# A change to a kernel

A Trainium2 kernel in raw Bass. Each change is traced through the code before it is run; then its result is given, and at the end why.

## The inputs

From the reference program:

~~~python
D_MODEL = 1024
BATCH = 1
SEQ = 512
DEPTH = 1
D_MIX = 2 * D_MODEL
D_POOL = D_MIX // 2
D_MLSTM = D_MIX - D_POOL
POOL_WINDOWS = (2, 4, 8, 16)
N_POOL_GROUPS = len(POOL_WINDOWS)
POOL_GROUP_DIM = D_POOL // N_POOL_GROUPS
N_HEADS = 4
HEAD_DIM = D_MLSTM // N_HEADS
QKV_BLOCK = 4
N_QKV_BLOCKS = D_MLSTM // QKV_BLOCK
CONV_WIDTH = 5
CHUNK = 128
N_DIRS = 2
EPS = 1e-6
NEG_INF = -1e30
DEPTH_2 = 2
N_MIXERS = 2
HEAD_DIM_2 = 64
ROPE_THETA = 10000.0
NORM_EPS = 1e-6
NSA_HEADS = 16
NSA_KV_HEADS = 4
CMP_LEN = 32
CMP_STRIDE = 16
CMP_HIDDEN = 256
SLC_LEN = 64
SLC_TOPK = 16
WIN_LEN = 512
FORCE_BONUS = 1e4
SLC_Q_CHUNK = 16
NSA_IN_DIM = NSA_HEADS * HEAD_DIM_2 + 6 * NSA_KV_HEADS * HEAD_DIM_2 + 3 * NSA_HEADS
SWA_HEADS = 16
SWA_KV_HEADS = 2
SWA_WINDOW = 128
SWA_IN_DIM = SWA_HEADS * HEAD_DIM_2 + 2 * SWA_KV_HEADS * HEAD_DIM_2
Q_BLOCK = 128
D_FF = 2816
CONV_WIDTH_2 = 3
N_A = (DEPTH_2 + 1) // 2
N_B = DEPTH_2 // 2
_drawn_inputs = setup_inputs
def setup_inputs(seed=0):
    out = dict(first_inputs(seed))
    for name, value in second_inputs(seed + 1).items():
        if name != "x":
            out[name + "_2"] = value
    return out
def setup_inputs(seed=0):
    import zlib
    import numpy as np
    out = dict(_drawn_inputs(seed))
    spreads = {}
    factors = {'conv_b': 3.187,
     'nsa_cmp_pe_2': 6.799,
     'nsa_gate_b_2': 3.787,
     'swa_b_qkv_2': 2.982,
     'swa_sinks_2': 59.28,
     'swa_b_o_2': 23.921,
     'ffn_conv_b_2': 3.977,
     'norm_mix_2': 6.056,
     'norm_ffn_2': 2.712,
     'norm_final_2': 7.768}
    for name, (base, spread) in spreads.items():
        noise = np.random.default_rng([zlib.crc32(name.encode()), seed]).standard_normal(out[name].shape)
        drawn = base * np.exp(spread * noise) if base else spread * noise
        out[name] = __import__('jax').numpy.asarray(drawn.astype(out[name].dtype))
    for name, factor in factors.items():
        out[name] = (out[name] * factor).astype(out[name].dtype)
    return out
~~~

## The kernel

This version passes the check below. Parts that the changes do not touch are left out, as marked.

~~~python
from contextlib import ExitStack
import numpy as np
import concourse.bass as bass
from concourse import mybir
F32 = mybir.dt.float32
F32R = mybir.dt.float32r
BF16 = mybir.dt.bfloat16
ALU = mybir.AluOpType
ACT = mybir.ActivationFunctionType
AX = mybir.AxisListType
P = 128
S = 512
# ... lines 13 to 17 left out
HD = 256
# ... lines 19 to 23 left out
DH = 64
# ... lines 25 to 36 left out
W0, T0, _w, _t = {}, {}, 0, 0
for _name, _n in STAGES:
    W0[_name], T0[_name] = _w, _t
# ... lines 40 to 45 left out
IN_AT = {t: p for p, t in enumerate(IN_ORDER)}
# ... lines 47 to 57 left out
        _last[BANK[-1]] = len(BANK) - 1
EDGES = ["wo_pool", "wo_m", "nsa_o", "gu0", "swa_o", "gu1"]
LAST_TILE = {"wo_pool": KT - 1, "wo_m": KT - 1, "nsa_o": KT - 1, "gu0": 2 * FT - 1, "swa_o": KT - 1, "gu1": 2 * FT - 1}
GATED = ["nsa", "gu0", "swa", "gu1"]
LOW_LAST = [(stage, 1) for stage in GATED] + [("wo_m", 2), ("nsa_o", 2), ("swa", 2), ("swa_o", 2)]
LEFT = [4, 5, 6, 7, 2, 3, 0, 1]
def x_left(stage, k):
    return (KT - 1) * EDGES.index(stage) + k + 1
def last_in_bank(bank, stage, n):
    return max((T0[stage] + j for j in range(n) if BANK[T0[stage] + j] == bank), default=-1)
XST = [("in", 8), ("wo_pool", 8), ("wo_m", 8), ("nsa", 8), ("gu0", 8), ("down0", FT),
       ("swa", 8), ("gu1", 8), ("down1", FT)]
X0, _x = {}, 0
for _name, _n in XST:
    X0[_name] = _x
    _x += _n
COLS, _c = {}, 0
for _name, _n in [("g_in", 8), ("g_out", 8), ("pool_scale", 8), ("conv_w", 40), ("conv_b", 8), ("mh", 8),
                  ("skip", 8), ("b_gates", 1), ("g_mix0", 8), ("g_mix1", 8), ("g_ffn0", 8), ("g_ffn1", 8),
                  ("g_fin", 8), ("b_q", 8), ("b_k", 1), ("b_v", 1), ("b_o", 8), ("fcw0", 3 * FT), ("fcw1", 3 * FT),
                  ("fcb0", FT), ("fcb1", FT), ("pe_k", 32), ("pe_v", 32)]:
    COLS[_name] = _c
    _c += _n
NCOL = _c
NROW = 64
LOW_PARTS = [7, 8, 9, 10]
MERGED = {"nsa_o": 3 * KT, "swa_o": NT * KT + 3 * KT}
MERGED_PARTS = {"nsa_o": (6, 7), "swa_o": (0, 6)}
# ... lines 86 to 93 stand in the diff
    return range(max(i - 1, 0), i + 1) if swa else range(i + 1)
OUT_DVE = 6
class Steps:
    def __init__(self, eng, sem):
        self.eng, self.sem, self.n, self.off = eng, sem, 0, 0
    def mark(self, ins):
        ins.then_inc(self.sem, 1)
        self.n += 1
        return self.n
    def wait(self, n=None):
        self.eng.wait_ge(self.sem, self.off + (self.n if n is None else n))
def build(nc, a):
    with ExitStack() as ctx:
        def sb(name, shape, dt=F32):
            return ctx.enter_context(nc.sbuf_tensor("sb_" + name, shape, dt))
        def sem(name):
            return ctx.enter_context(nc.semaphore(name))
        R = sb("resid", [P, KT, S])
        XH = sb("x_hi", [P, KT, S], F32R)
        XL = sb("x_lo", [P, KT, S], F32R)
        raw = sb("raw", [P, RAW, KT, P])
        WH = sb("w_hi", [P, SPL, KT, P], F32R)
        WL = sb("w_lo", [P, SPL, KT, P], F32R)
        cols = sb("cols", [P, NCOL])
        rows = sb("rows", [P, NROW])
        ident = sb("ident", [P, P])
        ones = sb("ones", [P, P])
        identb = sb("identb", [P, P], BF16)
# ... lines 122 to 125 left out
        PS = ctx.enter_context(nc.psum_tensor("ps", [P, 8, S], F32))
# ... lines 127 to 130 left out
        def carve(at, *shape):
            n = int(np.prod(shape))
            v = arena[:, at:at + n]
# ... lines 134 to 144 left out
        H = carve(o_u, NT, 1024)
# ... lines 146 to 161 left out
        ACOL = carve(o_nm + S, 8, DH)
# ... lines 163 to 177 left out
        VS, VW = carve(o + 10240, NT, NG, DH), carve(o + 11264, NT, NG, DH)
# ... lines 179 to 183 left out
        PE_ = carve(o1 + 8192, 2, 2, S)
        PT_ = carve(o1 + 10240, 2, 2, S)
# ... lines 186 to 189 left out
        WN = carve(o2, 2, 2, P)
# ... lines 191 to 193 left out
        BDV = carve(o2 + 1792, 2, 4, DH)
# ... lines 195 to 207 left out
        four = lambda at: small[:, at:at + 16].rearrange("p (v h r) -> p v h r", h=2, r=2)
        nmr, sums = four(138), four(20)
# ... lines 210 to 228 left out
        freed = sem("freed")
# ... lines 230 to 234 left out
        dve_step = sem("dve_step")
        act_step = sem("act_step")
        normed = sem("normed")
        gained = sem("gained")
        out_d, out_p = sem("out_d"), sem("out_p")
        down_added = sem("down_added")
        bd_ready = sem("bd_ready")
        pool_in = sem("pool_in")
        conv_ready, c_ready, mz_raw, mz_ready = sem("conv_ready"), sem("c_ready"), sem("mz_raw"), sem("mz_ready")
        pooled_ready, sz_ready, pool_mm, yp_ready = sem("pooled_ready"), sem("sz_ready"), sem("pool_mm"), sem("yp_ready")
        k_mm, k_out, vt_mm, vt_out, gate_mm, g16 = (sem(x) for x in ("k_mm", "k_out", "vt_mm", "vt_out", "gate_mm", "g16"))
        qk_mm, qk_out, bdt_ready = sem("qk_mm"), sem("qk_out"), sem("bdt_ready")
        g_placed, f_rest, nm_ready, fm_ready, emt_ready, cols_mm, acol_ready = (
            sem(x) for x in ("g_placed", "f_rest", "nm_ready", "fm_ready", "emt_ready", "cols_mm", "acol_ready"))
        a_ready, yg_ready = sem("a_ready"), sem("yg_ready")
        m_bc, s_mm1, wd_ready, w_exp, p_ready, num_mm, den_ready, fwd_out, bwd_out = (
            sem(x) for x in ("m_bc", "s_mm1", "wd_ready", "w_exp", "p_ready", "num_mm", "den_ready", "fwd_out",
                             "bwd_out"))
        var_ready, hstd, inv_ready, xhat, xhat_last, yt_mm, skip_ready, yc_ready, ym_ready = (
            sem(x) for x in ("var_ready", "hstd", "inv_ready", "xhat", "xhat_last", "yt_mm", "skip_ready", "yc_ready",
                             "ym_ready"))
        kv_ready = sem("kv_ready")
        tok_t, tok_out = sem("tok_t"), sem("tok_out")
        gt_raw, gt_ready = sem("gt_raw"), sem("gt_ready")
        xv_ready = sem("xv_ready")
        xb_ready, hid_mm, hid_ready, cmp_mm, cmp_ready = (
            sem(x) for x in ("xb_ready", "hid_mm", "hid_ready", "cmp_mm", "cmp_ready"))
        cs_mm, cs_arg, cs_exp, cs_norm, cs_t, cs_tout, cs_o, cs_out = (
            sem(x) for x in ("cs_mm", "cs_arg", "cs_exp", "cs_norm", "cs_t", "cs_tout", "cs_o", "cs_out"))
# ... lines 264 to 270 stand in the diff
        ff_conv, ff_silu, mid_ready, down_mm = sem("ff_conv"), sem("ff_silu"), sem("mid_ready"), sem("down_mm")
        out_done = sem("out_done")
        rstd_spread, rstd_copied, sq_pairs = sem("rstd_spread"), sem("rstd_copied"), sem("sq_pairs")
        block = ctx.enter_context(nc.Block())
        def psum(bank, n=S):
            return PS[:, bank, 0:n]
        def xst(name):
            return X0[name]
        @block.sync
        def _(sp):
            def constants():
                for dst, name in ((wqkv, "wqkv"), (bdm, "bdm"), (poolw, "pool_w"),
                                  (invc, "invc"), (wg, "wg"), (ident[:], "ident"), (rows[:], "rows"),
                                  (masks32, "masks"), (cmask32, "cmask"),
                                  *[(place_w[32 * q:32 * q + 16], "place") for q in range(4)]):
                    sp.dma_start(dst, a[name]).then_inc(consts_in, 16)
            sp.dma_start(R[:, 0, :], a["x"][:, 0, :]).then_inc(x_in[0], 16)
            sp.dma_start(raw[:, 0], a["w"][stored(0)]).then_inc(raw_in[0], 16)
            for k in (2, 4, 6, 7):
                sp.dma_start(R[:, k, :], a["x"][:, k, :]).then_inc(x_in[k], 16)
            sp.dma_start(raw[:, 1], a["w"][stored(1)]).then_inc(raw_in[1], 16)
            sp.dma_start(cols[:, KT:], a["cols"][:, KT:]).then_inc(cols_in, 16)
            for w in range(2, RAW):
                sp.dma_start(raw[:, w], a["w"][stored(w)]).then_inc(raw_in[w], 16)
            sp.wait_ge(zero_set, 3)
            constants()
            for w in range(RAW, NW):
                if w == RAW:
# ... lines 299 to 307 left out
        def _(pool):
# ... lines 309 to 311 left out
            step = Steps(pool, o_step)
            def attention_out(stage, units, v0, swa):
# ... lines 314 to 316 left out
                n, groups = (1 if swa else 2), len(units) // (1 if swa else 2)
                for u in range(groups):
                    c, pairs, m, i = units[n * u]
                    t = TO[u % 2][0][:, 0:pairs]
                    at = slice(P * i, P * (i + 1))
                    pool.wait_ge(o_done, v0 + n * u + 1)
                    if not swa:
                        step.mark(nc.gpsimd.tensor_tensor(t, t, CO[:, c:c + pairs, at], ALU.add))
                        pool.wait_ge(o_done, v0 + 2 * u + 2)
                        step.wait()
                        step.mark(nc.gpsimd.tensor_tensor(t, t, TO[u % 2][1][:, 0:pairs], ALU.add))
                        step.wait()
                    for r in range(pairs):
                        step.mark(nc.gpsimd.tensor_copy(XH[:, c + r, at], t[:, r]))
                        step.wait()
                        nc.gpsimd.tensor_tensor(XL[:, c + r, at], t[:, r], XH[:, c + r, at].bitcast(F32), ALU.subtract
                                                ).then_inc(merged, 1)
                    if swa and u in LOW_PARTS:
                        part = LOW_PARTS.index(u)
                        w, ks = W0[stage] + 1, slice(2 * part, 2 * part + 2)
# ... lines 337 to 342 left out
            def gated(js):
                for j in js:
# ... lines 345 to 347 left out
            for w in range(1, NW):
# ... lines 349 to 366 left out
                if w == GATES:
                    nc.gpsimd.tensor_tensor(WH[:, w % SPL, :, DH:DH + 3 * HQ], raw[:, w % RAW, :, 0:3 * HQ],
# ... lines 369 to 378 left out
            for n, k in enumerate(range(OUT_DVE, KT)):
# ... lines 380 to 382 left out
        def _(act):
# ... lines 384 to 404 left out
            def times_gain(ready, gain, behind=None, order=range(KT)):
                for n, k in enumerate(order):
                    if behind and k < KT - 1:
                        act.wait_ge(x_free, x_left(behind, k))
# ... lines 409 to 460 left out
            step.mark(nc.scalar.activation(t[64:128], PS[64:128, 6, :], ACT.Abs))
# ... lines 462 to 471 left out
            def forward_out(h, i):
                n = NT * h + i
                act.wait_ge(den_ready, n + 1)
                nc.scalar.activation(H[:, i, HD * h:HD * (h + 1)], PS[:, 2 * (i % 3), 0:HD], ACT.Copy, scale=dn[:, 2:3]
# ... lines 476 to 480 left out
            def decay(h, j):
                act.wait_ge(wd_ready, 2 * (h + 1))
                for d in range(2):
# ... lines 484 to 490 left out
                    if others[1] > others[0]:
                        nc.scalar.activation(w[:, rest:rest + others[1] - others[0]],
                                             PS[:, 6 + d, others[0]:others[1]], ACT.Exp, bias=bias)
# ... lines 494 to 498 left out
            for h in range(HEADS - 1):
# ... lines 500 to 503 left out
                if h == HEADS - 2:
# ... lines 505 to 507 left out
                    for n in range(12):
                        hh = H[:, n % NT, HD * (n // NT):HD * (n // NT + 1)]
                        nc.scalar.activation(hh, hh, ACT.Identity, scale=rv[:, n:n + 1], bias=mb[:, n:n + 1]).then_inc(xhat, 1)
# ... lines 511 to 533 left out
            def two_squares(k):
                act.wait_ge(freed, T0["wo_m"] + k + 1)
# ... lines 536 to 544 left out
            times_gain(lambda k: (freed, T0["wo_m"] + k + 1), "g_mix0", "wo_m", range(KT - 1))
            two_squares(KT - 2)
            times_gain(lambda k: (freed, T0["wo_m"] + KT), "g_mix0", None, [KT - 1])
# ... lines 548 to 558 left out
            def compressed_tokens(tokens):
                for n in tokens:
                    for hh in range(2):
                        half, to = slice(DH * hh, DH * hh + DH), slice(DH * (n % 2), DH * (n % 2) + DH)
                        tok = VC[half].rearrange("p j (c x) -> p j x c", x=CLEN // 2)
                        out = XB[1][to, n // 2].rearrange("p (j h) c -> p h j c", h=2)
                        nc.scalar.activation(out[:, hh, :, 0:CMP], tok[:, :, n % 16, n // 16:n // 16 + CMP], ACT.Identity,
                                             bias=cols[half, COLS["pe_v"] + n:COLS["pe_v"] + n + 1]).then_inc(xv_ready, 1)
            def hidden(kv, n):
                act.wait_ge(hid_mm, n)
                nc.scalar.activation(HID[kv], PS[:, 2 + kv, 0:2 * P].rearrange("p (a b c) -> p a b c", a=2, b=NG),
                                     ACT.Gelu_apprx_tanh).then_inc(hid_ready, 1)
            for j in range(4, 16):
                high(W0["nsa"] + j + 2)
                if j == 4:
                    act.wait_ge(freed, T0["nsa"] + 2)
# ... lines 575 to 593 left out
            def values_out(n):
                act.wait_ge(tok_t, n + 2)
                g = 2 * (n % 2)
                nc.scalar.copy((VS, VW)[n // 2][:, :, g:g + 2, 0:DH], psum(7).rearrange("p (t g d) -> p t g d", t=NT, d=DH)
# ... lines 598 to 620 left out
            def attention(units, v0, swa, last_query=None):
                def exps(v):
                    c, pairs, m, i = units[v - v0]
                    n = score_columns(i, swa)
                    if v >= 2:
                        act.wait_ge(pt_mm, 2 * (v - 1))
                    for hh in range(2):
                        act.wait_ge(nmax, 2 * v + hh + 1)
                        for r in range(pairs):
                            ins = nc.scalar.activation(PE_[:, v % 2, hh, n * r:n * (r + 1)],
                                                       PS[:, 2 + 2 * (v % 2) + hh, n * r:n * (r + 1)], ACT.Exp, scale=-1.0,
                                                       bias=nmr[:, v % 4, hh, r:r + 1],
                                                       accum_out=sums[:, v % 4, hh, r:r + 1])
                        ins.then_inc(p_exp, 1)
                def evac(v):
                    c, pairs, m, i = units[v - v0]
                    n = P * pairs * len(key_tiles(i, swa))
                    act.wait_ge(pt_mm, 2 * v + 2)
                    if v >= 2:
                        act.wait_ge(o_mm, v - 1)
                    nc.scalar.copy(PT_[:, v % 2, 1, 0:n], psum(7, n)).then_inc(pt_a, 1)
                def copy_weight(v):
                    c, pairs, m, i = units[v - v0]
                    act.wait_ge(o_mm, v + 1)
                    if v >= 2:
                        act.wait_ge(o_done, v - 1)
                    nc.scalar.copy(WB[:, v % 2, 0:pairs], PS[:, v % 2, 2 * P:2 * P + P * pairs].rearrange("p (r q) -> p r q", q=P)
                                   ).then_inc(w_copied, 1)
                last = v0 + len(units)
# ... lines 650 to 654 left out
                for v in range(v0, last):
                    if v + 1 < last:
# ... lines 657 to 665 left out
                copy_weight(last - 1)
            def residual_squares(stage, q):
                done = lambda k: (freed, T0[stage] + k + 1)
# ... lines 669 to 708 left out
            times_gain(lambda k: (freed, T0["nsa_o"] + k + 1), "g_ffn0", "nsa_o")
# ... lines 710 to 722 left out
            def add_bias(j):
                if j in (0, 9):
                    act.wait_ge(freed, T0["swa"] + j + 1)
                    b, bias = TB[:, j // 9], col("b_v") if j == 0 else col("b_q", 7)
                else:
                    act.wait_ge(q_scaled, j)
                    b, bias = psum(BANK[T0["swa"] + j]), col("b_k") if j == 1 else col("b_q", j - 2)
# ... lines 730 to 737 left out
            values = psum(7).rearrange("p (t g d) -> p t g d", t=NT, d=DH)
            nc.scalar.copy(VS[:, :, 0:2, 0:DH], values).then_inc(tok_out, 1)
            act.wait_ge(sink_ready, 1)
            nc.scalar.activation(VW[:, :, 0:2, 0:DH], values, ACT.Copy, scale=but_first).then_inc(tok_out, 1)
# ... lines 742 to 752 left out
            times_gain(lambda k: (freed, T0["swa_o"] + k + 1), "g_ffn1", "swa_o")
            ffn(1, 5)
            for n, k in enumerate(LEFT):
# ... lines 756 to 762 left out
            nc.scalar.activation(tok_std, PS[:, 4:8, 0], ACT.Sqrt, scale=1.0 / D, bias=eps).then_inc(std_ready, 1)
# ... lines 764 to 772 left out
        def _(dve):
            step = Steps(dve, dve_step)
            def split_rest(x, gain, order=range(KT), at=0):
                for n, k in enumerate(order):
                    dve.wait_ge(xh_ready, X0[x] + at + n + 1)
# ... lines 778 to 784 left out
            def add_two_squares(k):
                for n, total in enumerate((RMS, rstd[:])):
# ... lines 787 to 793 left out
            def product(stage, j):
                dve.wait_ge(tile_used, W0[stage] + j + 1)
                return BANK[T0[stage] + j]
# ... lines 797 to 799 left out
            def add_residual(stage, bias=None, tiles=range(KT), behind=None):
                for k in tiles:
# ... lines 802 to 807 left out
                    if behind and k >= 1:
                        behind(k - 1)
# ... lines 810 to 812 left out
            halves = (slice(0, KT // 2), slice(KT // 2, KT))
# ... lines 814 to 828 left out
            def set_up(j):
# ... lines 830 to 840 left out
                if j == 4:
                    for dst, src in ((identb[:], ident[:]), (masks[:], masks32), (cmask[:], cmask32)):
# ... lines 843 to 861 left out
            def pool_tile(p, j):
# ... lines 863 to 871 left out
                while sh < w:
# ... lines 873 to 875 left out
                    src, dst, sh = dst, (s1 if dst is s0 else s0), 2 * sh
# ... lines 877 to 888 left out
            for p, t in enumerate(IN_ORDER[:3 * KT]):
# ... lines 890 to 916 left out
            step.mark(nc.vector.scalar_tensor_tensor(lf[64:128], PS[64:128, 6, :], 0.0, t[64:128], ALU.min, ALU.subtract))
# ... lines 918 to 921 left out
            nc.vector.tensor_tensor(A[0:64], PS[0:64, 6, :], F[0:64], ALU.subtract).then_inc(a_ready, 1)
# ... lines 923 to 938 left out
            def products(h, js):
                if h >= 1:
                    dve.wait_ge(num_mm, 8 * h)
                for j in js:
                    dve.wait_ge(s_mm1, NT * h + j + 1)
                    for d in range(2):
# ... lines 945 to 947 left out
                        nc.vector.scalar_tensor_tensor(PW[d][:, offs[d][j]:offs[d][j] + hi_ - lo_], PS[:, 2 + j, lo_:hi_],
# ... lines 949 to 955 left out
            def head_out(h):
                for i in range(NT):
                    b = 2 * (i % 3)
                    den = PS[:, b:b + 2, 256]
# ... lines 960 to 971 left out
                    nc.vector.scalar_tensor_tensor(out, PS[:, b + 1, 0:HD], dn[:, 3:4], out, ALU.mult, ALU.add
# ... lines 973 to 1011 left out
            for n in range(12, 16):
                hh = H[:, n % NT, HD * (n // NT):HD * (n // NT + 1)]
                nc.vector.tensor_scalar(hh, hh, mv[:, n, 0:1], rv[:, n:n + 1], ALU.subtract, ALU.mult).then_inc(xhat_last, 1)
# ... lines 1015 to 1038 left out
            add_residual("wo_m", tiles=range(KT - 1), behind=behind_wo_m)
# ... lines 1040 to 1059 left out
            def compressed_tokens(groups):
                pe0 = COLS["pe_k"]
                for g in groups:
                    half = slice(DH * (g % 2), DH * (g % 2) + DH)
                    tok = KC[half, g // 2].rearrange("p (c x two) -> p two x c", two=2, x=8)
                    pe = cols[half, pe0:pe0 + CLEN].rearrange("p (m two) -> p two m", two=2)
                    for par in range(2):
                        for mh in range(2):
                            ins = nc.vector.tensor_tensor(
                                XB[0][DH * par:DH * par + DH, 8 * mh:8 * mh + 8, g, 0:CMP],
                                tok[:, par, :, mh:mh + CMP],
                                pe[:, par, 8 * mh:8 * mh + 8].unsqueeze(2).broadcast_to([DH, 8, CMP]), ALU.add)
                            ins.then_inc(xb_ready, 1)
            t0 = T0["nsa"]
# ... lines 1074 to 1083 left out
            for n, out in enumerate((KS[:, 0], KS[:, 1], KW[:, 0], KW[:, 1])):
# ... lines 1085 to 1088 left out
            def compressed_keys():
                dve.wait_ge(cmp_mm, 1)
                for odd in range(2):
                    q = slice(DH * odd, DH * odd + DH)
                    nc.vector.tensor_copy(BDK[q, :, CP * odd:CP * odd + CP],
                                          PS[q, 2, 2 * P:3 * P].rearrange("p (g o c) -> p g o c", g=2, o=2)[:, :, odd]
                                          ).then_inc(cmp_ready, 1)
            def compressed_values():
                dve.wait_ge(cmp_mm, 2)
                for r in range(4):
                    q = slice(32 * r, 32 * r + 32)
                    nc.vector.tensor_copy(BDV[q, :, r, :], PS[q, 4, 0:2 * P].rearrange("p (g d) -> p g d", g=2)[:, :, 0:DH]
                                          ).then_inc(cmp_ready, 1)
            for n in range(8):
                rotary(psum(product("nsa", 8 + n)), csr, snr, QN[:, n], float(DH) ** -0.5, t0 + 9 + n)
# ... lines 1104 to 1108 left out
            def c_arg(i):
                s_ = PS[:, 2:4, :].rearrange("p a (r c) -> p a r c", c=P)[:, :, :, 0:2 * CP]
# ... lines 1111 to 1158 left out
            halves = psum(7).rearrange("p (t o x) -> p t o x", o=2, x=DH)[:, :, :, 0:48]
# ... lines 1160 to 1168 left out
            tokens(3)
            c_arg(3)
            c_norm(2)
            c_norm(3)
            tokens(4)
            def last_chunk():
                for gp in range(2):
                    dve.wait_ge(cs_o, 2 * NT - 1 + gp)
                    nc.vector.tensor_copy(CO[:, 4 * gp:4 * gp + 4, P * (NT - 1):S], psum(4 + gp).rearrange("p (c t) -> p c t", t=P)
                                          ).then_inc(cs_out, 1)
            def attention(units, v0, swa, queries=None):
                def maxima(v):
                    c, pairs, m, i = units[v - v0]
                    n = pairs * score_columns(i, swa)
                    dve.wait_ge(s_mm, v + 1)
                    b = 2 + 2 * (v % 2)
                    s_ = PS[:, b:b + 2, 0:n].rearrange("p h (r n) -> p h r n", r=pairs)
                    low = nmr[:, v % 4, :, 0:pairs]
                    n = score_columns(i, swa)
                    mask = banded if swa and i >= 1 else causal[:, S - n:S]
                    if swa:
                        step.mark(nc.vector.tensor_copy(s_[:, :, :, 0], rows[:, 48:64].rearrange("p (h c) -> p h c", h=2)[:, :, c:c + pairs]))
                        step.wait()
                    for hh in range(2):
                        for r in range(pairs):
                            ins = nc.vector.tensor_tensor_reduce(s_[:, hh, r], s_[:, hh, r], mask, -1.0, 3e38, ALU.add, ALU.min,
                                                                 low[:, hh, r:r + 1])
                        ins.then_inc(nmax, 1)
# ... lines 1197 to 1203 stand in the diff
                def weight(v):
                    c, pairs, m, i = units[v - v0]
                    dve.wait_ge(p_exp, 2 * v + 2)
                    total, inv = sums[:, v % 4, :, 0:pairs], tot[:, :, 0:pairs]
                    out = WN[:, v % 2, 0:pairs].rearrange("p r (h d) -> p h r d", d=DH)
                    spread = lambda x: x.unsqueeze(3).broadcast_to([P, 2, pairs, DH])
                    if v >= 2:
                        dve.wait_ge(o_mm, v - 1)
                    if swa:
                        step.mark(nc.vector.reciprocal(inv, total))
                        step.wait()
                        nc.vector.tensor_copy(out, spread(inv)).then_inc(w_ready, 1)
                    else:
                        g = GT[:, i].rearrange("p (g r x) -> p g r x", g=NG, x=3)
                        g = g[:, 2 * (c // 4):2 * (c // 4) + 2, c % 4:c % 4 + pairs, 1 + m]
                        step.mark(nc.vector.reciprocal(inv, total))
                        step.wait()
                        nc.vector.tensor_tensor(out, spread(inv), spread(g), ALU.mult).then_inc(w_ready, 1)
                    dve.wait_ge(w_ready, v + 1)
                def output(v):
                    c, pairs, m, i = units[v - v0]
                    dve.wait_ge(o_mm, v + 1)
                    u = (v - v0) // (1 if swa else 2)
                    if u >= 2:
                        dve.wait_ge(merged, chunks[u - 2])
                    dve.wait_ge(w_copied, v + 1)
                    nc.vector.tensor_tensor(TO[u % 2][m][:, 0:pairs], PS[:, v % 2, 0:P * pairs].rearrange("p (r q) -> p r q", q=P),
                                            WB[:, v % 2, 0:pairs], ALU.mult).then_inc(o_done, 1)
                chunks, done = [], NT * KT if swa else 0
                for c, pairs, m, i in units:
                    if m == (0 if swa else 1):
                        done += pairs
                        chunks.append(done)
                last = v0 + len(units)
# ... lines 1238 to 1249 left out
                for v in range(v0, last):
                    if v + 2 < last:
                        maxima(v + 2)
                    if v + 1 < last:
                        evac(v + 1)
                        weight(v + 1)
                    if v > v0:
                        output(v - 1)
                    if queries and 1 <= v - v0 <= 4:
                        queries(1 + v - v0)
                output(last - 1)
            def banded_mask():
                step.mark(nc.vector.tensor_scalar(but_first, ident[:, 0:1], -1.0, 1.0, ALU.mult, ALU.add))
# ... lines 1263 to 1265 left out
            def ffn(layer):
                st, t0 = f"gu{layer}", T0[f"gu{layer}"]
# ... lines 1268 to 1303 left out
                for n, k in enumerate(LEFT):
# ... lines 1305 to 1314 left out
            add_residual("nsa_o", tiles=range(KT - 1), behind=lambda k: k and add_square(3, k))
# ... lines 1316 to 1327 left out
            t0 = T0["swa"]
# ... lines 1329 to 1335 left out
            def turned(j):
                dve.wait_ge(qb_ready, j + 1)
                rotary(psum(BANK[t0 + j]), cs, sn, KS[:, 0] if j == 1 else QN[:, j - 2],
                       1.0 if j == 1 else float(DH) ** -0.5, t0 + j + 1)
            def queries(n):
                if n == 0:
                    turned(8)
                if n == 1:
                    scaled(9)
                if n == 2:
                    dve.wait_ge(qb_ready, 10)
                    step.mark(nc.vector.scalar_tensor_tensor(TS, TB[:, 1], -(float(DH) ** -0.5), sn, ALU.mult, ALU.mult))
                if n == 3:
                    step.wait()
                    step.mark(nc.vector.scalar_tensor_tensor(TB[:, 1], TB[:, 1], float(DH) ** -0.5, cs, ALU.mult, ALU.mult))
# ... lines 1351 to 1357 left out
            for j in range(2, 9):
                scaled(j)
                turned(j - 1)
            attention(SWA_UNITS, len(NSA_UNITS), True, queries)
            add_residual("swa_o", "b_o", tiles=range(KT - 1), behind=lambda k: k and add_square(5, k))
# ... lines 1363 to 1380 left out
        def _(pe):
# ... lines 1382 to 1394 left out
            def channel_major(stage, j, n):
                w, t = W0[stage] + j, T0[stage] + j
# ... lines 1397 to 1400 left out
                if j == 0 and stage != "in" and stage not in MERGED:
                    for n_, k in enumerate(order):
# ... lines 1403 to 1405 left out
                    for n_, k in enumerate(order):
# ... lines 1407 to 1410 left out
                if w == GATES:
                    for x in (XH, XL):
                        for k in range(KT):
                            ins = mm(psum(BANK[t]), WH[:, s, k], x[:, k], start=(x is XH and k == 0), stop=(x is XL and k == KT - 1))
                    ins.then_inc(tile_used, 1)
                    return
                if (stage, j) in LOW_LAST:
                    for x in (XH, XL):
                        for k in range(KT):
                            mm(psum(BANK[t]), WH[:, s, k], x[:, k], start=(x is XH and k == 0), stop=False)
# ... lines 1421 to 1486 left out
            def merged_part(stage, j, ks):
                w, t = W0[stage] + j, T0[stage] + j
# ... lines 1489 to 1498 left out
            def linear(stage, n=KT, q=None, first=0):
                for j in range(first, n):
# ... lines 1501 to 1504 left out
                    if j == {"in": 3, "swa": 2}.get(stage, 1) and q is not None:
# ... lines 1506 to 1512 left out
            def first_two(stage):
                w, t = W0[stage], T0[stage]
                s0, s1 = w % SPL, (w + 1) % SPL
                order = list(enumerate(LEFT if stage == "swa" else range(KT)))
# ... lines 1517 to 1539 left out
            def hidden_product(kv):
                pe.wait_ge(*((xv_ready, 64) if kv else (xb_ready, 16)))
                pe.wait_ge(consts_in, 16 * 18)
                for ht in range(2):
                    for m in range(16):
                        ins = mm(PS[:, 2 + kv, P * ht:P * (ht + 1)], CW1[kv][:, m, P * ht:P * (ht + 1)],
                                 XB[kv][:, m].rearrange("p g c -> p (g c)"), start=(m == 0), stop=(m == 15))
                ins.then_inc(hid_mm, 1)
            def compressed_values():
                pe.wait_ge(kv_ready, 1)
                pe.wait_ge(freed, T0["nsa"] + 15)
                for gp in range(2):
                    for ht in range(2):
                        ins = mm(PS[:, 4, P * gp:P * (gp + 1)], HIDR[:, 2 * ht + gp].rearrange("p r c -> p (r c)"),
                                 CW2[:, 1, ht], start=(ht == 0), stop=(ht == 1))
                ins.then_inc(cmp_mm, 1)
            def turn_values(n, src, ready, value, bank_free):
# ... lines 1557 to 1559 left out
                for i in range(NT):
                    ins = nc.tensor.transpose(PS[:, 7, P * i:P * (i + 1)], src[:, P * i:P * (i + 1)], ident[:])
                ins.then_inc(tok_t, 1)
            def head_scores(h, js=range(NT)):
                for j in js:
# ... lines 1565 to 1570 left out
            def merge_maps(n):
# ... lines 1572 to 1574 left out
                for j in range(4 * n, 4 * n + 4):
                    ins = mm(PS[:, 7, P * (j % 4):P * (j % 4) + P], BDT[1][:, j], BDT[0][:, j], start=True, stop=True)
# ... lines 1577 to 1592 left out
            for j in range(KT):
# ... lines 1594 to 1601 left out
                for i in range(NT):
                    ins = mm(PS[:, 5, P * i:P * (i + 1)], U[:, j, UPAD + P * i:UPAD + P * (i + 1)],
                             BD[2][:, j].rearrange("p a b -> p (a b)"), start=True, stop=True)
                ins.then_inc(vt_mm, 1)
                if j % 2 == 1:
                    for q in range(4):
                        n = j - 1 + q // 2
                        ins = mm(PS[32 * q:32 * q + 32, 7, :], wgm[:, 16 * (q % 2) + n], U[:, n, UPAD:UPAD + S] if q % 2 else C[:, n],
# ... lines 1610 to 1621 left out
            def maxima_rows(h):
# ... lines 1623 to 1629 left out
                for d in range(2):
                    q = slice(32 * d, 32 * d + 32)
                    mm(psum(6 + d), ident[q, 32 * d + h:32 * d + h + 1].broadcast_to([32, P]), NM[q], start=True, stop=True
                       ).then_inc(m_bc, 1)
            def numerator(h, i, d):
                js = range(i + 1) if d == 0 else range(i, NT)
                for j in js:
                    at = offs[d][j] + (P * (i - j) if d == 0 else P * i)
                    ins = mm(PS[:, 2 * (i % 3) + d, 0:257], PW[d][:, at:at + P], V1[:, j, h], start=(j == js[0]), stop=(j == js[-1]))
                return ins
            def numerators(h):
# ... lines 1641 to 1644 left out
                if early:
                    pe.wait_ge(freed, T0["wo_pool"] + 6)
# ... lines 1647 to 1650 left out
                for i in range(NT):
# ... lines 1652 to 1657 left out
                    for d in range(2):
                        if i == 0:
                            pe.wait_ge(freed, T0["wo_pool"] + (3 + d if h == 0 else min(4 + h, 6)))
                        numerator(h, i, d).then_inc(num_mm, 1)
            def turn_head(j):
# ... lines 1663 to 1671 left out
                for i in range(NT):
                    ins = nc.tensor.transpose(PS[:, TURNED[j], P * i:P * (i + 1)], H[:, i, P * j:P * (j + 1)], ident[:])
# ... lines 1674 to 1676 left out
            pe.wait_ge(freed, T0["wo_pool"] + 2)
            for n, src in ((0, gr[3]), (1, gr[5])):
                for i in range(NT):
                    ins = nc.tensor.transpose(PS[:, 1, 64 * (4 * n + i):64 * (4 * n + i) + 64], src[0:64, P * i:P * (i + 1)],
                                              ident[0:64, 0:64])
# ... lines 1682 to 1710 left out
            for ht in range(2):
                ins = mm(PS[:, 2, 2 * P:3 * P], CW2[:, 0, ht], HID[0][:, ht].rearrange("p g c -> p (g c)"), start=(ht == 0), stop=(ht == 1))
# ... lines 1713 to 1715 left out
            def c_scores(i):
                if i == 0:
                    pe.wait_ge(freed, T0["nsa"] + 16)
# ... lines 1719 to 1721 left out
                for gp in range(2):
                    mm(psum(2 + gp).rearrange("p (r c) -> p r c", c=P), identb[:],
                       cmask[:, i].unsqueeze(1).broadcast_to([P, 4, P]), start=True, stop=False)
                    for r in range(4):
                        ins = mm(PS[:, 2 + gp, P * r:P * (r + 1)], QN[:, 4 * gp + r, P * i:P * (i + 1)], BDK[:, gp],
                                 start=False, stop=(r == 3))
                ins.then_inc(cs_mm, 1)
            def c_turn(i):
# ... lines 1730 to 1732 left out
                for n in range(4):
                    ins = nc.tensor.transpose(PS[:, 6, P * n:P * (n + 1)],
                                              SX[i % 2][:, 4 * n:4 * n + 4].rearrange("p r c -> p (r c)"), ident[:])
                ins.then_inc(cs_t, 1)
            def c_out(i):
                pe.wait_ge(cs_tout, i + 1)
                pe.wait_ge(cmp_ready, 6)
                for c in range(KT):
# ... lines 1741 to 1743 left out
                    ins = mm(PS[:, 4 + gp, P * r:P * (r + 1)], BDV[:, gp, 2 * (c % 2):2 * (c % 2) + 2].rearrange("p r d -> p (r d)"),
# ... lines 1745 to 1747 left out
            def last_tile_part(ks):
                w, t = W0["nsa"] + 20, T0["nsa"] + 20
# ... lines 1750 to 1758 left out
            t0 = T0["nsa"]
# ... lines 1760 to 1774 left out
            turn_values(3, TM, freed, t0 + 20, 3)
            c_out(1)
            c_turn(2)
            last_tile_part(range(4, KT))
            c_out(2)
            c_turn(3)
            def last_chunk():
                turn_values(4, TS, freed, t0 + 21, 4)
                c_out(3)
                pe.wait_ge(tok_out, 4)
                pe.wait_ge(freed, T0["nsa_o"])
            def attention(stage, units, v0, swa, lead=None, last_tile=None):
                def score(v):
                    c, pairs, m, i = units[v - v0]
                    js = key_tiles(i, swa)
                    n, k0 = score_columns(i, swa), P * js[0]
                    K = KS[:, 0] if swa else (KS, KW)[m][:, c // 4]
                    if v - v0 >= 2 or v >= 2 and not swa:
                        pe.wait_ge(p_exp, 2 * (v - 1))
                    if swa:
                        pe.wait_ge(*((q_last, 1) if c == 6 else (freed, T0["swa"] + 2 + c + pairs)))
                    if swa and v == v0 + 1:
                        pe.wait_ge(freed, T0["swa"] + 7)
                    s_ = [PS[:, 2 + 2 * (v % 2) + hh, 0:n * pairs].rearrange("p (r n) -> p r n", r=pairs) for hh in range(2)]
                    to = 1 if swa else 0
                    k1 = k0 + P * len(js)
                    for r in range(pairs):
                        for hh in range(2):
                            half = slice(DH * hh, DH * hh + DH)
# ... lines 1804 to 1836 stand in the diff
                score(v0)
                if lead:
                    lead()
                    turn(v0)
                    pe.wait_ge(cs_out, 2 * NT)
                score(v0 + 1)
                if last_tile:
                    last_tile()
                    pe.wait_ge(freed, T0["swa"] + 8)
                    pe.wait_ge(tok_out, 6)
                    turn(v0)
                for v in range(v0, last):
                    if v + 2 < last:
                        score(v + 2)
# ... lines 1851 to 1864 stand in the diff
                merged_part(stage, 0, range(most, KT))
                merged_part(stage, 1, range(3, KT))
            def ffn(layer, q):
                st, sd = f"gu{layer}", f"down{layer}"
                w0, t0, x0 = W0[st], T0[st], X0[st]
                wd, xd = W0[sd], X0[sd]
                linear(st, 2 * FT, q)
                order = sorted(range(KT), key=lambda k: last_in_bank(k, st, 2 * FT))
                for f in range(FT):
                    s, x = (wd + f) % SPL, f % 4
                    pe.wait_ge(tile_split, wd + f)
                    pe.wait_ge(xh_ready, xd + f + 1)
                    if f == 0:
                        for k in order:
                            if last_in_bank(k, st, 2 * FT) >= 0:
                                pe.wait_ge(freed, last_in_bank(k, st, 2 * FT) + 1)
                            mm(psum(k), WH[:, s, k], XH[:, x], start=True, stop=False)
                            mm(psum(k), WL[:, s, k], XH[:, x], start=False, stop=False)
                        pe.wait_ge(xl_ready, xd + 1)
                        for k in order:
                            ins = mm(psum(k), WH[:, s, k], XL[:, x], start=False, stop=False)
                        ins.then_inc(tile_used, 1)
                        continue
                    pe.wait_ge(xl_ready, xd + f + 1)
                    for n, k in enumerate(LEFT if f == FT - 1 else range(KT)):
                        mm(psum(k), WH[:, s, k], XH[:, x], start=False, stop=False)
                        mm(psum(k), WH[:, s, k], XL[:, x], start=False, stop=False)
                        ins = mm(psum(k), WL[:, s, k], XH[:, x], start=False, stop=(f == FT - 1))
# ... lines 1893 to 1897 left out
            pe.wait_ge(o_done, len(NSA_UNITS))
            linear("nsa_o", first=2)
# ... lines 1900 to 1903 left out
            linear("swa", 9, 4, first=2)
            attention("swa_o", SWA_UNITS, len(NSA_UNITS), True, None, lambda: channel_major("swa", 9, 10))
            pe.wait_ge(o_done, len(NSA_UNITS) + len(SWA_UNITS))
            linear("swa_o", first=2)
            ffn(1, 5)
            pe.wait_ge(down_added, KT + 4)
            for n, squares in enumerate((SQ6[0], SQ6[2], RMS)):
                pe.wait_ge(*((sq_pairs, n + 1) if n < 2 else (sq_acc, 7 * 6 + 3)))
                for i in range(NT):
                    ins = mm(PS[:, 4 + i, 0:1], squares[:, P * i:P * (i + 1)], ones[:, 0:1], start=(n == 0), stop=(n == 2))
# ... lines 1914 to 1916 left out
            for bank in (2, 3):
                for i in range(NT):
                    ins = nc.tensor.transpose(PS[:, bank, P * i:P * (i + 1)], tok_rstd[:, i:i + 1].broadcast_to([P, P]), ident[:])
# ... lines 1920 to 1927 left out
def _constants():
# ... lines 1929 to 1941 left out
    inv = np.float32(10000.0) ** (-np.arange(0, DH, 2, dtype=np.float32) / np.float32(DH))
# ... lines 1943 to 1950 left out
    return {
        "ident": np.eye(P, dtype=np.float32),
# ... lines 1953 to 1957 left out
def _layout(i):
# ... lines 1959 to 1961 left out
    head_nsa = [(2 * (c // 4) + hh) * 4 + c % 4 for c in range(8) for hh in range(2)]
    head_swa = [hh * 8 + c for c in range(8) for hh in range(2)]
    rot = lambda heads: np.concatenate([h * DH + PERM for h in heads])
    flat = lambda heads: np.concatenate([h * DH + np.arange(DH) for h in heads])
    nw = f["nsa_w_in_2"][0]
    kv = lambda n: nw[:, HQ * DH + 256 * n:HQ * DH + 256 * (n + 1)]
    gates = np.zeros((D, P), np.float32)
    gates[:, 0:48] = nw[:, HQ * DH + 6 * 256:]
    k4, k2 = rot(range(4)), rot(range(2))
    nsa = np.concatenate([kv(1), kv(0)[:, k4], kv(2)[:, k4], kv(4)[:, k4], nw[:, :HQ * DH][:, rot(head_nsa)],
                          gates, kv(3), kv(5)], 1)
    sw, sbias = f["swa_w_qkv_2"][0], f["swa_b_qkv_2"][0]
    swa = np.concatenate([sw[:, HQ * DH:HQ * DH + P][:, k2], sw[:, :HQ * DH][:, rot(head_swa)], sw[:, HQ * DH + P:]], 1)
# ... lines 1975 to 1987 left out
    for name, v in (("g_in", f["norm_in_g"][0]), ("g_out", f["norm_out_g"]), ("pool_scale", f["pool_scale"][0]),
# ... lines 1989 to 1991 left out
                    ("b_q", sbias[:HQ * DH][rot(head_swa)]), ("b_k", sbias[HQ * DH:HQ * DH + P][k2]),
                    ("b_v", sbias[HQ * DH + P:]),
# ... lines 1994 to 2000 left out
    row = np.concatenate([f["nsa_gate_b_2"][0], f["swa_sinks_2"][0]])
    w1, w2 = f["nsa_cmp_w1_2"][0], f["nsa_cmp_w2_2"][0]
    w1 = [w1[0].reshape(CLEN, DH, 256)[:, PERM].reshape(16, P, 256), w1[1].reshape(16, P, 256)]
# ... lines 2004 to 2026 left out
~~~

## The check

Each version is built for the chip and then run in the instruction-level simulator with its race detector on. The run must end, and the outputs must be finite and agree with the reference within bounds. A version can fail by a data race, a semaphore race, a deadlock, NaN or inf, wrong values, a read of memory that it has not written, or a refusal by the build. The simulator fills memory that was never written with NaN and refuses most reads of bytes that still belong to an earlier tile. The race detector takes semaphore waits and drains, with what follows from them, as order. Queue order serves between TensorE's matmuls and transposes, except in the row-tile case below; on another engine it does not order a compute instruction's write after an earlier compute instruction's read, whatever the distance. It also counts as data races, when nothing orders them, two engines on one PSUM bank and 32-partition quadrant, reads included; two matmuls from different row tiles of one tiling mode into one bank and quadrant; and two Pool instructions in which different Q7 cores both read or both write the same 16 partitions, the cores being counted from each operand's start partition. A wait on an engine's compute instruction covers its earlier compute instructions. Most reads of SBUF or PSUM bytes last written under another tensor's name are refused, padding included.

## Change 1, to the kernel above

~~~diff
--- before.py
+++ after.py
@@ -86,8 +86,7 @@
 TURNED = [6, 7, 4, 5, 0, 1, 6, 7]
 NSA_UNITS = [(c, 1 if i >= 2 else 2, m, i) for i in range(NT) for c in range(0, 8, 1 if i >= 2 else 2) for m in range(2)]
 SWA_UNITS = [(c, 2, 0, i) for cs_, is_ in (((0, 2, 4), (1, 2, 0)), ((6,), (0, 1, 2)), ((0, 2, 4, 6), (3,))) for i in is_ for c in cs_]
-def maxima_done(v):
-    return 2 * v + 2
+HALVES = (slice(0, P // 2), slice(P // 2, P))
 def score_columns(i, swa):
     return P * len(key_tiles(i, swa)) + (1 if swa and i == 0 else 0)
 def key_tiles(i, swa):
@@ -264,7 +263,7 @@
         s_mm, nmax, p_exp, pt_mm, pt_d, pt_a, w_ready, w_copied, o_mm, o_done, merged = (
             sem(x) for x in ("s_mm", "nmax", "p_exp", "pt_mm", "pt_d", "pt_a", "w_ready", "w_copied",
                              "o_mm", "o_done", "merged"))
-        o_step = sem("o_step")
+        o_step, w_half = sem("o_step"), sem("w_half")
         qb_ready, q_scaled = sem("qb_ready"), sem("q_scaled")
         sink_ready = sem("sink_ready")
         q_last = sem("q_last")
@@ -1197,7 +1196,7 @@
                 def evac(v):
                     c, pairs, m, i = units[v - v0]
                     n = P * pairs * len(key_tiles(i, swa))
-                    dve.wait_ge(pt_mm, 2 * v + 1)
+                    dve.wait_ge(pt_mm, 2 * v + 2)
                     if v >= 2:
                         dve.wait_ge(o_mm, v - 1)
                     nc.vector.tensor_copy(PT_[:, v % 2, 0, 0:n], psum(6, n)).then_inc(pt_d, 1)
@@ -1804,33 +1803,51 @@
                             ins = mm(s_[hh][:, r, to:n], QN[half, c + r, P * i:P * (i + 1)], K[half, k1 - n + to:k1],
                                      start=(r == 0), stop=(r == pairs - 1))
                     ins.then_inc(s_mm, 1)
-                def turn(v):
+                def turn(v, behind=None):
                     c, pairs, m, i = units[v - v0]
+                    js, n = key_tiles(i, swa), score_columns(i, swa)
+                    blocks = pairs * len(js)
                     for hh in range(2):
                         pe.wait_ge(p_exp, 2 * v + hh + 1)
-                        if v >= 1:
-                            pe.wait_ge(pt_a if hh else pt_d, v)
-                        js, n = key_tiles(i, swa), score_columns(i, swa)
-                        for b in range(pairs * len(js)):
-                            at = n * (b // len(js) + 1) - P * (len(js) - b % len(js))
-                            ins = nc.tensor.transpose(PS[:, 6 + hh, P * b:P * (b + 1)], PE_[:, v % 2, hh, at:at + P], ident[:])
+                        if v >= 1 and hh == 0:
+                            pe.wait_ge(pt_d, v)
+                            pe.wait_ge(pt_a, v)
+                        for b in range(blocks):
+                            at, to = n * (b // len(js) + 1) - P * (len(js) - b % len(js)), DH * (blocks * hh + b)
+                            for q, rows_ in enumerate(HALVES):
+                                ins = nc.tensor.transpose(PS[:, 6 + q, to:to + DH], PE_[rows_, v % 2, hh, at:at + P], ident[rows_, rows_])
                         ins.then_inc(pt_mm, 1)
-                def output(v):
+                        if behind is not None:
+                            if hh:
+                                pe.wait_ge(w_half, behind + 1)
+                            ins = turn_weight(behind, HALVES[hh])
+                            if not hh:
+                                ins.then_inc(w_half, 1)
+                def turn_weight(v, rows_):
+                    if v >= 2:
+                        pe.wait_ge(o_done, v - 1)
+                    if last_tile and v < v0 + 2:
+                        pe.wait_ge(freed, T0["swa"] + 9 + v - v0)
+                    pe.wait_ge(w_ready, v + 1)
+                    for r in range(units[v - v0][1]):
+                        to = P * (2 + r)
+                        ins = nc.tensor.transpose(PS[:, v % 2, to + rows_.start:to + rows_.stop], WN[rows_, v % 2, r], ident[rows_, rows_])
+                    return ins
+                def output(v, turned):
                     c, pairs, m, i = units[v - v0]
                     pe.wait_ge(pt_d, v + 1)
                     pe.wait_ge(pt_a, v + 1)
-                    if v >= 2:
-                        pe.wait_ge(o_done, v - 1)
-                    pe.wait_ge(w_ready, v + 1)
-                    for r in range(pairs):
-                        nc.tensor.transpose(PS[:, v % 2, P * (2 + r):P * (3 + r)], WN[:, v % 2, r], ident[:])
+                    if not turned:
+                        turn_weight(v, slice(0, P)).then_inc(w_half, 1)
                     js = key_tiles(i, swa)
+                    blocks = pairs * len(js)
                     for n, j in enumerate(js):
                         V = VW if (j < i if swa else m) else VS
                         for hh in range(2):
                             g = hh if swa else 2 * (c // 4) + hh
-                            pt = PT_[:, v % 2, hh, 0:P * pairs * len(js)].rearrange("p (r j q) -> p j r q", r=pairs, q=P)
-                            ins = mm(PS[DH * hh:DH * hh + DH, v % 2, 0:P * pairs].rearrange("p (r q) -> p r q", q=P), V[:, j, g],
+                            pt = PT_[:, v % 2, :, DH * blocks * hh:DH * blocks * (hh + 1)].rearrange(
+                                "p h (r j q) -> p j r h q", r=pairs, q=DH)
+                            ins = mm(PS[DH * hh:DH * hh + DH, v % 2, 0:P * pairs].rearrange("p (r h q) -> p r h q", h=2, q=DH), V[:, j, g],
                                      pt[:, n], start=(n == 0), stop=(n == len(js) - 1))
                     ins.then_inc(o_mm, 1)
                 last = v0 + len(units)
@@ -1851,14 +1868,13 @@
                     if v + 2 == last and not swa:
                         pe.wait_ge(p_exp, 2 * (last - 1))
                         merged_part(stage, 0, range(MERGED_PARTS[stage][0]))
-                    if v == v0 and not swa:
-                        output(v)
+                    first = v == v0 and not swa
+                    if first:
+                        output(v, False)
                     if v + 1 < last:
-                        turn(v + 1)
-                    if last_tile and v < v0 + 2:
-                        pe.wait_ge(freed, T0["swa"] + 9 + v - v0)
-                    if v > v0 or swa:
-                        output(v)
+                        turn(v + 1, None if first else v)
+                    if not first:
+                        output(v, v + 1 < last)
                 early, most = MERGED_PARTS[stage]
                 merged_part(stage, 0, range(early, most))
                 merged_part(stage, 1, range(3))
~~~

### Trace

1. The diff in order.
   - `maxima_done` is removed and `HALVES` (rows 0–63, 64–127) is added.
   - Semaphore `w_half` is added.
   - DVE `evac` waits `pt_mm >= 2v+2` instead of `2v+1`.
   - `turn` transposes 64-row halves, rows half q into bank 6+q, and can carry the weight transposes of `behind`.
   - `turn_weight` takes over the waits `o_done`, `freed` and `w_ready`, and writes bank v%2 from column 256.
   - PE `output` reads `PT_` in a new layout.
   - The PE loop passes `behind=v`; the old `freed` wait left the loop.

2. Names and operands. The printed lines never call `maxima_done`; `exps` spells out `2 * v + hh + 1`. Whether a left-out line calls it cannot be seen. A half transpose has input `PE_[rows_, ..., at:at+P]` [64,128], identity `ident[rows_, rows_]` [64,64] and output [128,64]. Both operands start at partition 0 or at 64. `ident[64:128, 64:128]` is a 64×64 identity, loaded with `ident`. The weight halves write `to+0:to+64` and `to+64:to+128`, which together make up the old 128 columns.

3. Do the columns fit and match? `to = DH*(blocks*hh + b)`. With NSA i=3, pairs=1, there are 4 blocks; the last is hh=1, b=3, to=448, ending at 512, the bank's end. With i=1, pairs=2, there are also 4 blocks. SWA has at most 2*2=4. `evac` copies n=128*blocks columns, which equals 2*64*blocks, so every byte read was written. `output` takes `DH*blocks*hh` onward and splits it as `(r j q)` with q=64; b was r*len(js)+j, which matches. Index h of `PT_` is the bank, hence the query half. The output view `(r h q)` puts query 64h+q of pair r at 128r+64h+q, the old place. Both operands are partition plus three free dims. The values are unchanged.

4. Row tiles in banks 6 and 7. Can row tiles 0 and 64 meet in one bank? For hh=0 and hh=1 alike, q=0 goes to bank 6 and q=1 to bank 7, so each bank sees one row tile from these transposes. Scores use half hh in bank 2+2*(v%2)+hh, also one row tile per bank.

5. Row tiles in bank v%2. Here both halves land in one bank and all quadrants, so queue order is not enough. Half 0 ends with `ins.then_inc(w_half, 1)`, and half 1 comes after `pe.wait_ge(w_half, behind + 1)`. Counts: NSA v=0 goes through `output(v, False)`, whose whole transpose raises `w_half` to 1. At v=1, `turn(2, 1)` raises it to 2 and waits 2. A middle trip, v=20: raised to 21, waits 21. NSA has 16+32=48 units; v=47 is untransposed in advance and raises it to 48. SWA starts with v0=48: `turn(48)` has no behind, `turn(49, 48)` raises to 49 and waits 49. With pairs=2 the increment sits on r=1, which covers r=0. All increments are PE's own and each value is reached in one way, so the wait is not ambiguous. Half 0 of v against half 1 of v-2 in the same bank is separated by `o_done >= v-1`, which rests on DVE's `output(v-2)`, itself behind `o_mm`.

6. Is bank v%2 free when the weights go there early? Its readers are ACT `copy_weight(v-2)` and DVE `output(v-2)`. DVE waits `w_copied` first and then gives `o_done` = v-1, which `turn_weight` awaits. In between PE only touches bank (v-1)%2 and banks 2–7 in the printed lines. The transposes clear has_written bits, which the Trainium skill's PSUM page says happens over the whole bank, but the matmuls of `output(v)` come later with `start=(n == 0)`, so no open sum there is broken. For SWA v=48 and 49 the `freed` waits T0+9 and T0+10 now stand inside `turn_weight`, before the first write.

7. Are banks 6 and 7 guarded? `turn(v)` waits `pt_d >= v` and `pt_a >= v` at hh=0, so both earlier evacuations have ended before bank 7 is touched early. Nothing reads them again until `pt_mm >= 2v+2`: DVE was raised to that and ACT already had it. The count sits on the last q=1 transpose, and matmuls complete in program order per the Trainium skill's TensorE page, so the q=0 ones are covered. For NSA v=0 no such wait exists, but `last_chunk` awaits `tok_out` 4, the values' fourth copy out of bank 7, and `c_out(3)` awaits `cs_tout` 4 for bank 6. For SWA v=48 `freed` T0+8 and `tok_out` 6 precede `turn(v0)`.

8. Slots in SBUF. `exps(v)` awaits `pt_mm >= 2(v-1)`, the second half of `turn(v-2)`, the last reader of the `PE_` slot. `weight(v+1)` awaits `o_mm >= v`; the WN reads of v-1 were issued before that matmul. `PT_` is rewritten at `o_mm >= v-1`. These all hold.

9. Does the new position deadlock? `pt_mm` 2v+4 now lies behind `turn_weight(v)` half 0, which needs `w_ready` v+1 and `o_done` v-1. DVE gives `weight(v)` and `output(v-2)` in iteration v-1, before `evac(v+1)` in iteration v asks for `pt_mm` 2v+4. `maxima(v+2)` stands between and needs `score(v+2)`, which PE issues before `turn(v+1)`. At v=2: `o_done` 1 comes from iteration 1, `evac(3)` from iteration 2. `output(v-2)` needs `copy_weight(v-2)`; the ACT loop lines are left out, but the single `copy_weight(last - 1)` after its loop shows a lag of at most one, so that copy precedes `evac(v+1)`.

10. The same question for `freed` in SWA. The loop runs `queries(2)` from v-v0=1, so `queries(0)` and `queries(1)`, which give tiles 8 and 9, must lie in the left-out lines before the loop, ahead of `evac(49)` and `evac(50)`. Tile 9's matmul runs in `last_tile()` before `turn(v0)`. No cycle shows. Last trip, v=63: no `turn`, `output(63, False)` does the whole transpose after `o_done` 62.

11. Weighing: no fault was found. The riskiest new access is the pair of 64-row weight transposes into one bank, closed by `pe.wait_ge(w_half, behind + 1)`. What remains open is the unseen ACT loop and any unseen use of `maxima_done`. The forecast is that the version passes.

Verdict before the run: it passes the check (chance of passing: 84 in 100).

### Result

The version passed the check. It also gave the right result on a Trainium2 chip.

## Why change 1 passed

A near version failed with a data race:

~~~text
PsumBankConflict: PSUM bank conflict (core 0): PE WRITE(ps) and the earlier PE WRITE(ps) both use PSUM bank 1, partitions 0-31, and nothing orders them: the earlier instruction is PE instruction #2130 and engine PE is only synchronized with PE instructions through #2120. PSUM collision: two Tensor Engine matmuls from different row tiles (stationary operands at SBUF partitions 0 and 64, tiling mode 64x128) write the same PSUM bank quadrant (partitions 0-127 and 0-127) without ordering. The PE array runs different row tiles of one tiling mode concurrently; on trn2 this is NRT error 1004 (PSUM_COLLISION) at 4 or more fp32 columns per matmul and silently wrong sums at 1-2 columns.
[cut]
~~~

From that version to this one:

~~~diff
--- before.py
+++ after.py
@@ -264,5 +264,5 @@
             sem(x) for x in ("s_mm", "nmax", "p_exp", "pt_mm", "pt_d", "pt_a", "w_ready", "w_copied",
                              "o_mm", "o_done", "merged"))
-        o_step = sem("o_step")
+        o_step, w_half = sem("o_step"), sem("w_half")
         qb_ready, q_scaled = sem("qb_ready"), sem("q_scaled")
         sink_ready = sem("sink_ready")
@@ -1819,5 +1819,9 @@
                         ins.then_inc(pt_mm, 1)
                         if behind is not None:
-                            turn_weight(behind, HALVES[hh])
+                            if hh:
+                                pe.wait_ge(w_half, behind + 1)
+                            ins = turn_weight(behind, HALVES[hh])
+                            if not hh:
+                                ins.then_inc(w_half, 1)
                 def turn_weight(v, rows_):
                     if v >= 2:
@@ -1828,5 +1832,6 @@
                     for r in range(units[v - v0][1]):
                         to = P * (2 + r)
-                        nc.tensor.transpose(PS[:, v % 2, to + rows_.start:to + rows_.stop], WN[rows_, v % 2, r], ident[rows_, rows_])
+                        ins = nc.tensor.transpose(PS[:, v % 2, to + rows_.start:to + rows_.stop], WN[rows_, v % 2, r], ident[rows_, rows_])
+                    return ins
                 def output(v, turned):
                     c, pairs, m, i = units[v - v0]
@@ -1834,5 +1839,5 @@
                     pe.wait_ge(pt_a, v + 1)
                     if not turned:
-                        turn_weight(v, slice(0, P))
+                        turn_weight(v, slice(0, P)).then_inc(w_half, 1)
                     js = key_tiles(i, swa)
                     blocks = pairs * len(js)
~~~

The place most likely to break is PSUM bank v%2, where both 64-row halves of `WN` are now transposed. `ident[rows_, rows_]` and `WN[rows_, v % 2, r]` start at partition 0 for the first half and at 64 for the second, so the halves are different row tiles. Each writes all 128 output partitions of the same bank. The PSUM page states that different row tiles may not access one bank at the same time and that software must order them; TensorE queue order does not.

The order comes from `ins.then_inc(w_half, 1)` on the last transpose of half 0 and `pe.wait_ge(w_half, behind + 1)` before half 1. The untransposed path also raises `w_half` once per unit, which keeps the count at v+1 in both stages.

The near version differs in exactly these lines: it calls `turn_weight(behind, HALVES[hh])` with no increment and no wait. Its message names PE writes to bank 1 from stationary operands at partitions 0 and 64, mode 64x128, with PE synchronised only through #2120 when the earlier write is #2130. Bank 1 is likely the weight bank of an odd v.

The other half transposes avoid the matter: `PS[:, 6 + q, ...]` gives each row half its own bank.

The trace in hindsight. The forecast was right. Step 5 decided it: both weight halves meet in one bank and the `w_half` count orders them; its values 1, 2, 21, 48 and 49 recount correctly for 48 NSA units. Step 4 correctly clears banks 6 and 7.

Step 10's last trip recounts correctly too: `SWA_UNITS` has 9+3+4 = 16 units, so with v0=48 the last is v=63, and `output(63, False)` awaits `o_done` 62.

Steps 9 and 10 rested on left-out lines, the ACT loop and the DVE code before its loop; step 2 left open an unseen use of `maxima_done`. The pass settles these for the simulator, and the chip run gave the right result.

To carry over. When a full-height TensorE transpose is split into row halves, check whether the halves write one PSUM bank and quadrant; if they do, look for what orders them: an explicit drain between them, or a wait before the second that covers the first, as here through a semaphore increment on the first, with the count kept on every path.
